# A change to a kernel

A Trainium2 kernel in Tile. Each change is traced through the code before it is run; then its result is given, and at the end why.

## The inputs

From the reference program:

~~~python
D_MODEL = 1024
BATCH = 1
SEQ = 256
DEPTH = 2
HEAD_DIM = 64
N_SB_HEADS = 12
SB_WIDTH = N_SB_HEADS * HEAD_DIM
N_MEM_HEADS = 4
MEM_WIDTH = N_MEM_HEADS * HEAD_DIM
MEM_TOKENS = 256
MIX_WIDTH = SB_WIDTH + MEM_WIDTH
POOL_WINDOWS = (2, 4, 8, 16)
N_POOL_GROUPS = len(POOL_WINDOWS)
POOL_WIDTH = SB_WIDTH
POOL_GROUP = POOL_WIDTH // N_POOL_GROUPS
D_FF = -(-8 * D_MODEL // (3 * 256)) * 256
SB_BLOCK = 128
N_A_LAYERS = DEPTH // 2
N_B_LAYERS = DEPTH - N_A_LAYERS
EPS = 1e-6
DEPTH_2 = 1
N_HEADS_A = 8
N_IDX_HEADS = 8
IDX_DIM = 32
TOPK_TOKENS = 256
N_HEADS_B = 8
N_KV_GROUPS_B = 2
HEADS_PER_GROUP = N_HEADS_B // N_KV_GROUPS_B
CMP_BLOCK = 32
CMP_STRIDE = 16
CMP_HIDDEN = 128
SLC_BLOCK = 64
N_SLC_BLOCKS = 16
WINDOW = 512
FORCED_SCORE = 1.0e4
N_BUCKETS = 32
MAX_DISTANCE = 128
D_FF_2 = 4 * D_MODEL
Q_BLOCK_A = 128
Q_BLOCK_B = 64
W_QA = N_HEADS_A * HEAD_DIM
W_KA = HEAD_DIM
W_VA = HEAD_DIM
W_QI = N_IDX_HEADS * IDX_DIM
W_KI = IDX_DIM
W_WI = N_IDX_HEADS
def setup_inputs(seed=0):
    out = dict(first_inputs(seed))
    for name, value in second_inputs(seed + 1).items():
        if name != "x":
            out[name + "_2"] = value
    return out
def setup_inputs(seed=0):
    import zlib
    import numpy as np
    out = dict(_drawn_inputs(seed))
    spreads = {}
    factors = {'mem_norm': 8.0,
     'kv_norm': 2.841,
     'b_norm_mix': 4.897,
     'norm_mix_2': 3.283,
     'cmp_pe_k_2': 8.0,
     'cmp_pe_v_2': 3.078,
     'norm_mlp_2': 3.141,
     'norm_final_2': 2.727}
    for name, (base, spread) in spreads.items():
        noise = np.random.default_rng([zlib.crc32(name.encode()), seed]).standard_normal(out[name].shape)
        drawn = base * np.exp(spread * noise) if base else spread * noise
        out[name] = __import__('jax').numpy.asarray(drawn.astype(out[name].dtype))
    for name, factor in factors.items():
        out[name] = (out[name] * factor).astype(out[name].dtype)
    return out
~~~

## The kernel

This version passes the check below. Parts that the changes do not touch are left out, as marked.

~~~python
import math
from collections import deque
import numpy as np
import concourse.bass as bass
import concourse.tile as tile
from concourse import mybir
F = mybir.dt.float32
R = mybir.dt.float32r
BF = mybir.dt.bfloat16
ACT = mybir.ActivationFunctionType
OP = mybir.AluOpType
AX = mybir.AxisListType
D = 1024
# ... lines 14 to 26 left out
GAINS = ("a_norm_mix", "mem_norm", "a_norm_ffn", "kv_norm", "b_norm_mix", "b_norm_ffn",
         "final_norm", "norm_mix_2", "norm_mlp_2")
def rows_block(w, ks, cols, kc=128):
    return [w[k * kc:(k + 1) * kc][:, cols] for k in ks]
def plan():
    units = []
    def add(name, pieces):
        n = sum(sum(c1 - c0 for c0, c1 in cs) for _, _, _, cs in pieces)
        assert n <= UNIT, (name, n)
        units.append((name, n, pieces))
    def wide(name, arr, cols, per):
        for i in range(NCH // per):
            add(f"{name}{i}", [(arr, (i * per + k) * 128, 128, cols) for k in range(per)])
    def tall(name, arr, cols):
        add(name, [(arr, k * 128, 128, cols) for k in range(NCH)])
    def deep(name, arr, rows):
        for k in rows:
            add(f"{name}{k}", [(arr, k * 128, 128, [(0, 1024)])])
    def ffn(p, gu, down):
        nb = D_FF // 256
        for b in range(nb + 1):
            if b < nb:
                wide(f"{p}_gu{b}_", gu, [(256 * b, 256 * b + 256), (D_FF + 256 * b, D_FF + 256 * b + 256)], 2)
# ... lines 50 to 53 left out
    for c in range(2):
        tall(f"a_qm{c}", "a_w_in", [(768 + 128 * c, 896 + 128 * c)])
    for c in range(2):
        tall(f"a_mk{c}", "a_w_mem_kv", [(128 * c, 128 * c + 128)])
    for u in range(2):
        add(f"a_grp{u}", [("grp", 0, 128, [(1024 * u, 1024 * u + 1024)])])
    wide("a_mv", "a_w_mem_kv", [(256, 512)], 4)
    for c in range(2):
        tall(f"b_mk{c}", "b_w_mem_kv", [(128 * c, 128 * c + 128)])
# ... lines 63 to 66 left out
    wide("b_w", "w_kv", [(1280, 1536)], 4)
    for c in range(6):
        tall(f"b_k{c}", "w_kv", [(128 * c, 128 * c + 128)])
        tall(f"b_q{c}", "b_w_q", [(128 * c, 128 * c + 128)])
    for c in range(2):
        tall(f"b_qm{c}", "b_w_q", [(768 + 128 * c, 896 + 128 * c)])
    deep("b_out", "b_w_out", range(8))
    ffn("b", "b_w_gu", "b_w_down")
    o = IN2
    kv = o["kv_b"]
# ... lines 77 to 87 stand in the diff
        tall(f"c_qb{c}", "w_in_2", qb(c))
    tall("c_kw", "w_in_2", [br(4)])
    tall("c_ka", "w_in_2", [(o["k_a"], o["k_a"] + 64)] * 2)
    for c in range(4):
        tall(f"c_qa{c}", "w_in_2", [(o["q_a"] + 128 * c, o["q_a"] + 128 * c + 128)])
    for g in (2, 3, 0, 1):
        wide(f"c_g{g}_", "w_in_2", [(o["gates"] + 512 * g, o["gates"] + 512 * g + 512)], 2)
    for x in "ba":
        for h in range(2):
            for u in range(2):
                add(f"c_br{x}{h}{u}", [("w_branch_" + x, (2 * u + k) * 128, 128, [(512 * h, 512 * h + 512)])
# ... lines 99 to 101 left out
    for b in range(nb + 1):
        if b < nb:
            wide(f"c_mi{b}_", "w_mlp_in", [(512 * b, 512 * b + 512)], 2)
# ... lines 105 to 108 left out
    tiles = []
# ... lines 110 to 115 left out
class Kernel:
    def __init__(self, tc, ins, out, units):
# ... lines 118 to 121 left out
        self.V, self.A, self.G, self.T = nc.vector, nc.scalar, nc.gpsimd, nc.tensor
# ... lines 123 to 126 left out
        self.raw, self.split = {}, {}
# ... lines 128 to 133 left out
        self.raw[i] = self.wpool.tile([128, UNIT], F, name="raw", bufs=RAW_BUFS)
        self.nc.sync.dma_start(out=self.raw[i][:, :n], in_=self.ins["weights"][i, :, :n])
    def queue_split(self):
# ... lines 137 to 140 left out
        name, n, _ = self.units[i]
# ... lines 142 to 144 left out
        def p0():
            self.A.activation(out=hi[:, :n], in_=self.raw[i][:, :n], func=ACT.Copy)
# ... lines 147 to 178 left out
    def bank(self, name, bufs=None):
        if bufs is None:
            bufs = {"mm": 2, "tr": 2}.get(name, 1)
        return self.psum.tile([128, 512], F, name=name, bufs=bufs)
# ... lines 183 to 188 left out
    def split_into(self, hi, lo, src, gain=None):
        if gain is None:
            self.A.activation(out=hi, in_=src, func=ACT.Copy)
            self.V.tensor_tensor(out=lo, in0=src, in1=hi.bitcast(F), op=OP.subtract)
        else:
            self.A.activation(out=hi, in_=src, func=ACT.Copy, scale=gain)
            self.V.scalar_tensor_tensor(out=lo, in0=src, scalar=gain, in1=hi.bitcast(F),
                                        op0=OP.mult, op1=OP.subtract)
    def new_set(self, name, chunks=8):
        return (self.sets.tile([128, chunks, 256], R, name=name + "hi"),
                self.sets.tile([128, chunks, 256], R, name=name + "lo"))
    TURN_BANKS = {(0, 0): ("tr", "tr"), (1, 0): ("acc0", "acc1"), (0, 1): ("acc2", "acc3"), (1, 1): ("tr", "tr")}
    TURN_AFTER = {(0, 0): 2, (1, 0): 3, (0, 1): 6, (1, 1): 3}
    def norm_T(self, src, t, half, sets, banks=None):
        for p, name in enumerate(banks or self.TURN_BANKS[t, half]):
            b = self.bank(name)
            ks = [4 * half + 2 * p + c for c in range(2)]
            for c, k in enumerate(ks):
                self.T.transpose(b[:, c * 128:(c + 1) * 128], src[t][:, k * 128:(k + 1) * 128], self.ident)
            for (hi, lo), gain in sets:
                for c, k in enumerate(ks):
                    self.A.activation(out=hi[:, k, t * 128:t * 128 + 128], in_=b[:, c * 128:(c + 1) * 128],
                                      func=ACT.Copy, scale=gain[:, k:k + 1])
                for c, k in enumerate(ks):
                    sl = (slice(None), k, slice(t * 128, t * 128 + 128))
                    self.V.scalar_tensor_tensor(out=lo[sl], in0=b[:, c * 128:(c + 1) * 128], scalar=gain[:, k:k + 1],
                                                in1=hi[sl].bitcast(F), op0=OP.mult, op1=OP.subtract)
    def table(self, func):
        self.A.activation(out=self.scrap, in_=self.mhalf, func=func)
    def rms(self, src, t, out):
        ss = self.small.tile([128, 2], F, name="ss", bufs=4)
        junk = self.small.tile([128, D], F, name="junk", bufs=1)
        self.A.activation(out=junk, in_=src[t], func=ACT.Square, accum_out=ss[:, 0:1])
        self.V.tensor_scalar(out=ss[:, 1:2], in0=ss[:, 0:1], scalar1=1.0 / D, scalar2=1e-6, op0=OP.mult, op1=OP.add)
        self.G.tensor_tensor(out=out[:, t:t + 1], in0=ss[:, 1:2], in1=self.mhalf, op=OP.pow)
    def spread(self, r, name):
        b = self.bank("tr")
        for t in range(2):
            self.T.transpose(b[:, t * 128:(t + 1) * 128], r[:, t:t + 1].to_broadcast([128, 128]), self.ident)
# ... lines 228 to 235 stand in the diff
            us = [self.get(f"{name}{u}") for u in range(u0, u0 + step)]
            for t in range(2):
                for j, w in enumerate(us):
                    for kk in range(per):
                        k = (u0 + j) * per + kk
                        self.mm3(ps[t][:, :n], xs, w, (slice(None), k, slice(t * 128, t * 128 + 128)),
                                 (slice(None), slice(kk * n, kk * n + n)), k == 0, k == NCH - 1)
                        if k == NCH - 1:
                            done(t, ps[t][:, :n])
                        if n > 300 or kk % 2:
                            self.tick()
                            yield
    def proj_tall(self, name, xs, done):
        w = self.get(name)
        b = self.bank("mm")
        for k in range(NCH):
            self.mm3(b[:, :256], w, xs, (slice(None), slice(k * 128, k * 128 + 128)),
                     (slice(None), k), k == 0, k == NCH - 1)
            if k == NCH - 1:
                done(b[:, :256])
            if k % 2:
                self.tick()
                yield
    def deep(self, name, ks, parts, acc, done, last=True, first=True):
        ks = list(ks)
        groups = [[k] for k in ks[:-2]] + [ks[-2:]] if last else [[k] for k in ks]
        for group in groups:
            ws = [self.get(f"{name}{k}") for k in group]
            for t in range(2):
                for h in range(2):
                    for k, w in zip(group, ws):
                        xs, kk = parts(k)
                        end = last and k == ks[-1]
                        self.mm3(acc[t][h], xs, w, (slice(None), kk, slice(t * 128, t * 128 + 128)),
                                 (slice(None), slice(h * 512, h * 512 + 512)), first and k == ks[0], end)
                        if end:
                            done(t, h, acc[t][h])
                        self.tick()
# ... lines 274 to 283 stand in the diff
                self.defer(self.TURN_AFTER[t, h], lambda: self.norm_T(self.x, t, h, sets))
            if h == 1 and tail is not None:
                self.defer(8 if t == 0 else 5, lambda: tail(t))
        return done
    def ffn(self, p, nb, nc_, up, dn, xs, r, done, kind):
        acc = None
        parts = {}
        wk = self.ffn_pool
        def act(b):
            pt = [None, None]
            def finish(t, ps):
                a = wk.tile([128, nc_ * 128], F, name="fa", bufs=3)
                s = wk.tile([128, nc_ * 128], F, name="fs", bufs=2)
                if kind == "swiglu":
                    self.A.activation(out=s, in_=ps[:, :256], func=ACT.Silu, scale=r[:, t:t + 1])
                    self.V.scalar_tensor_tensor(out=a, in0=ps[:, 256:512], scalar=r[:, t:t + 1], in1=s,
                                                op0=OP.mult, op1=OP.mult)
                else:
                    self.A.activation(out=s, in_=ps, func=ACT.Relu, scale=r[:, t:t + 1])
                    self.V.tensor_tensor(out=a, in0=s, in1=s, op=OP.mult)
# ... lines 304 to 306 left out
                def turn():
                    hi, lo = parts[b]
                    if nc_ == 2:
                        if t == 0:
                            pt[0] = self.bank("tr")
# ... lines 312 to 316 left out
                    else:
                        q = self.bank("tr")
# ... lines 319 to 324 left out
        for b in range(nb + 1):
            if b < nb:
                yield from self.proj_wide(f"{p}_{up}{b}_", xs, 512, 2, act(b))
            if b:
                if acc is None:
                    acc = self.accs()
                pb = parts.pop(b - 1)
                yield from self.deep(f"{p}_{dn}", range(nc_ * (b - 1), nc_ * b),
                                     lambda k: (pb, k - nc_ * (b - 1)), acc, done,
                                     first=b == 1, last=b == nb)
    def pipeline(self, jobs):
        n = len(jobs)
        for i in range(n + 3):
            if i < n:
                while not jobs[i][0]():
                    yield
                jobs[i][1]()
                yield
            if 0 <= i - 2 < n:
                jobs[i - 2][2]()
                yield
            if 0 <= i - 3 < n:
                jobs[i - 3][3]()
                yield
    def copy_out(self, out, src):
# ... lines 350 to 352 left out
        else:
            self.A.activation(out=out, in_=src, func=ACT.Copy)
    def mem_attention(self, pool, qT, kT, v, o_bank, finish, zbanks):
# ... lines 356 to 358 left out
        def job(n, t, hh):
            def scores():
                z = st[n] = self.bank(zbanks[n % len(zbanks)])
# ... lines 362 to 366 left out
            def weights():
                z = st[n]
                mx = self.small.tile([128, 4], F, name="mx", bufs=4)
                self.V.tensor_reduce(out=mx[:, 0:2], in_=z.rearrange("p (j s) -> p j s", j=2), axis=AX.X, op=OP.max)
                self.V.tensor_scalar(out=mx[:, 2:4], in0=mx[:, 0:2], scalar1=-1.0, scalar2=None, op0=OP.mult)
# ... lines 372 to 434 left out
                tc.tile_pool(name="keep", bufs=1) as self.keep, \
                tc.tile_pool(name="sets", bufs=1) as self.sets, \
                tc.tile_pool(name="small", bufs=1) as self.small, \
                tc.tile_pool(name="psum", bufs=1, space=bass.MemoryType.PSUM) as self.psum, \
# ... lines 439 to 445 left out
    def go(self, *gens):
        live = deque(gens)
        while live:
            g = live.popleft()
            try:
                next(g)
                live.append(g)
            except StopIteration:
                pass
    def start(self):
        nc, ins, keep = self.nc, self.ins, self.keep
# ... lines 457 to 464 left out
        self.G.affine_select(out=self.ident, in_=self.ident, pattern=[[1, 128]], base=0, channel_multiplier=-1,
                             compare_op=OP.is_equal, fill=0.0)
        self.mhalf = keep.tile([128, 1], F, name="mhalf")
# ... lines 468 to 470 left out
        self.V.tensor_copy(out=self.identb, in_=self.ident)
        strict = self.small.tile([128, 128], F, name="strict")
        self.G.memset(strict, 0.0)
        self.G.affine_select(out=strict, in_=strict, pattern=[[-1, 128]], base=0, channel_multiplier=1,
                             compare_op=OP.is_gt, fill=NEG)
        self.strict = keep.tile([128, 128], BF, name="strictb")
        self.V.tensor_copy(out=self.strict, in_=strict)
        for _ in range(RAW_BUFS - 1):
            self.load()
    def gain(self, name):
        i = GAINS.index(name) * 8
        return self.gains[:, i:i + 8]
# ... lines 483 to 493 left out
            d = self.dram.tile([16, 512], F, name="line")
# ... lines 495 to 499 left out
    def layer_a(self):
        tc, nc, ins = self.tc, self.nc, self.ins
        with tc.tile_pool(name="a", bufs=1) as pool:
            xs, ms = self.new_set("s1"), self.new_set("s2")
# ... lines 504 to 522 left out
            def u_done(c0):
                def done(t, ps):
# ... lines 525 to 544 left out
            rb = self.spread(r, "rb")
            qm = pool.tile([128, 2, 256], F, name="qm")
            def q_done(dst, scale, rb):
                def done(ps):
                    self.V.scalar_tensor_tensor(out=dst, in0=ps, scalar=scale, in1=rb, op0=OP.mult, op1=OP.mult)
                return done
# ... lines 551 to 565 left out
            mk = {l: pool.tile([128, 2, 256], F, name="mk" + l) if l == "a" else
                  self.keep.tile([128, 2, 256], F, name="mk" + l) for l in "ab"}
            mv = {l: [pool.tile([128, 256], F, name=f"mva{t}") if l == "a" else
                      self.keep.tile([128, 256], F, name=f"mvb{t}") for t in range(2)] for l in "ab"}
            self.mk, self.mv = mk, mv
            def mk_done(dst):
                def done(ps):
                    self.V.tensor_tensor(out=dst, in0=ps, in1=rmb, op=OP.mult)
                return done
            def mv_done(dst):
                def done(t, ps):
# ... lines 577 to 601 left out
            xs = self.new_set("s2")
            r = self.small.tile([128, 2], F, name="r", bufs=2)
            self.go(self.deep("a_out", range(8), lambda k: (cat, k), self.accs(),
                              self.residual([(xs, self.gain("a_norm_ffn"))], lambda t: self.rms(self.x, t, r))))
        with tc.tile_pool(name="af", bufs=1) as self.ffn_pool:
            self.xs_k, self.xs_q = self.new_set("s1"), self.new_set("s2")
            self.r = self.small.tile([128, 2], F, name="r", bufs=2)
            self.go(self.ffn("a", D_FF // 256, 2, "gu", "dn", xs, r,
                             self.residual([(self.xs_k, self.gain("kv_norm"))],
                                           lambda t: self.rms(self.x, t, self.r)), "swiglu"))
    def layer_b(self):
        tc, nc = self.tc, self.nc
        xk, xq, r = self.xs_k, self.xs_q, self.r
        with tc.tile_pool(name="b", bufs=1) as pool:
            v = [pool.tile([128, 768], F, name=f"v{t}") for t in range(2)]
            def v_done(c0):
                def done(t, ps):
                    n = ps.shape[-1]
                    self.A.activation(out=v[t][:, c0:c0 + n], in_=ps, func=ACT.Copy, scale=r[:, t:t + 1])
                return done
            n = 8
            for h in range(2):
                for t in range(2):
                    self.defer(n, lambda t=t, h=h: self.norm_T(self.x, t, h, [(xq, self.gain("b_norm_mix"))]))
                    n += 3
            self.go(self.proj_wide("b_v", xk, 512, 2, v_done(0)))
            self.go(self.proj_wide("b_w", xk, 256, 4, v_done(512)))
            rb = self.spread(r, "rb")
# ... lines 630 to 633 left out
            def projections():
                for c in range(6):
                    yield from self.proj_tall(f"b_k{c}", xk, self.q_done(kT[:, c], 1.0, rb))
                    yield from self.proj_tall(f"b_q{c}", xq, self.q_done(qT[:, c], 0.125, rb))
                    ready[0] = c + 1
                for c in range(2):
                    yield from self.proj_tall(f"b_qm{c}", xq, self.q_done(qm[:, c], 0.125, rb))
            zeros = pool.tile([128, 256], F, name="zeros")
            self.G.memset(zeros, 0.0)
            E = [pool.tile([128, 384], F, name=f"E{i}") for i in range(3)]
            for e in E:
                self.G.memset(e[:, 255:384:128], 1.0)
# ... lines 646 to 650 left out
            def job(h):
                j, rows = h // 2, 64 * (h % 2)
                def scores():
                    if ready[0] <= j:
                        return False
                    z = st[h] = self.bank(f"acc{h % 3}")
                    self.head_scores(z, qT, kT[:, j], rows, j, extra)
                    return True
                def weights():
# ... lines 660 to 662 left out
                    self.A.activation(out=nt, in_=z[:, :384], func=ACT.Sigmoid, scale=-1.0)
                    self.A.activation(out=sig, in_=z[:, :384], func=ACT.Sigmoid)
                    for a, b in ((0, 256), (256, 384)):
                        n = b - a - 1
                        self.V.tensor_tensor_scan(out=e[:, a:b - 1][:, ::-1], data0=nt[:, a + 1:b][:, ::-1],
                                                  data1=zeros[:, :n], initial=1.0, op0=OP.mult, op1=OP.add)
                    self.V.tensor_tensor(out=sig, in0=sig, in1=e, op=OP.mult)
# ... lines 670 to 672 left out
                def mix():
                    if h % 4 == 0:
                        ob[h // 4] = self.bank("acc3" if h < 8 else "mm")
# ... lines 676 to 679 left out
                    if hh == 3:
                        os = pool.tile([128, 2, 256], F, name="os", bufs=2)
                        self.A.activation(out=os, in_=o.rearrange("p (t c) -> p t c", t=2), func=ACT.Copy)
                        self.defer(2, lambda: self.feature_major(os, cat, h // 4 * 2))
                return scores, weights, turn, mix
            self.go(projections(), self.pipeline([job(h) for h in range(12)]))
            o_bank = self.bank("mm")
            self.go(self.mem_attention(pool, qm, self.mk["b"], self.mv["b"], o_bank,
                                       lambda o: self.defer(3, lambda: self.feature_major(o, cat, 6)),
                                       ["acc0", "acc1", "acc2"]))
            xs = self.new_set("s1")
            r = self.small.tile([128, 2], F, name="r", bufs=2)
            self.go(self.deep("b_out", range(8), lambda k: (cat, k), self.accs(),
# ... lines 693 to 712 stand in the diff
        tc, nc, ins = self.tc, self.nc, self.ins
        xs, r = self.xs, self.r12
        H = self.H
        with tc.tile_pool(name="c", bufs=1) as pool:
            gates = pool.tile([128, 2, 2048], F, name="gates")
            for i, x in enumerate("kv"):
                nc.gpsimd.dma_start(out=gates[:, i], in_=ins["cmp_w1_" + x])
            w2 = {x: pool.tile([128, 2, 64], F, name="w2" + x) for x in "kv"}
            pe = {x: pool.tile([128, 16], F, name="pe" + x) for x in "kv"}
            for x in "kv":
                for i in range(2):
                    nc.gpsimd.dma_start(out=w2[x][:, i], in_=ins["cmp_w2_" + x])
                nc.gpsimd.dma_start(out=pe[x], in_=ins["cmp_pe_" + x])
            hmask = pool.tile([128, 8], F, name="hmask")
            nc.gpsimd.dma_start(out=hmask, in_=ins["hmask"])
            cb = pool.tile([128, 2, 8, 16], F, name="cb")
            self.G.memset(cb, NEG)
            self.G.tensor_copy(out=cb[:, 1, :, 0:15], in_=H[:, 8:16, 0:225:16][:, :, ::-1])
            self.G.tensor_copy(out=cb[:, 0, :, 0:7], in_=H[:, 8:16, 0:97:16][:, :, ::-1])
# ... lines 732 to 738 stand in the diff
            vw = [tok[t][:, 224:352] for t in range(2)]
            rb = self.spread(r, "rb")
            sg = pool.tile([128, 2, 24], F, name="sg")
            for t in range(2):
                self.A.activation(out=sg[:, t], in_=tok[t][:, 8:32], func=ACT.Exp, scale=-1.0)
            self.V.tensor_scalar(out=sg, in0=sg, scalar1=1.0, scalar2=None, op0=OP.add)
            self.V.reciprocal(out=sg, in_=sg)
            f = {}
            for n, c in (("qi", 2), ("ki", 1), ("ks", 1), ("kw", 1), ("ka", 1), ("qb", 4)):
                f[n] = pool.tile([128, c, 256], F, name=n)
            def feat(n, c=0, scale=1.0, suffix=True):
                return self.proj_tall(f"c_{n}{c if f[n].shape[1] > 1 else ''}", xs, self.q_done(f[n][:, c], scale, rb))
            score = pool.tile([128, 384], F, name="score")
            selneg = pool.tile([128, 384], BF, name="selneg")
            zs = deque(["acc0", "acc1"])
            def index_scores():
                for h in range(8):
                    rows = slice(32 * (h % 4), 32 * (h % 4) + 32)
                    z = self.bank(zs[0])
                    zs.rotate(1)
                    q = f["qi"][rows, h // 4]
                    k = f["ki"][rows, 0]
                    tp = (32 * (h % 4), 0)
                    self.T.matmul(z[:, 0:256], q[:, 128:256], k, start=True, stop=True, tile_position=tp)
                    self.T.matmul(z[:, 256:384], q[:, 0:128], k[:, 0:128], start=True, stop=True, tile_position=tp)
                    s = pool.tile([128, 512], F, name="tmp", bufs=2)
                    self.A.activation(out=s[:, :384], in_=z[:, :384], func=ACT.Relu, scale=1.0 / 16)
                    for t, sl in ((1, slice(0, 256)), (0, slice(256, 384))):
                        if h == 0:
                            self.V.tensor_scalar(out=score[:, sl], in0=s[:, sl], scalar1=wi[t][:, h:h + 1],
                                                 scalar2=None, op0=OP.mult)
                        else:
                            self.V.scalar_tensor_tensor(out=score[:, sl], in0=s[:, sl], scalar=wi[t][:, h:h + 1],
                                                        in1=score[:, sl], op0=OP.mult, op1=OP.add)
                    yield
                for sl in (slice(128, 256), slice(256, 384)):
                    self.G.affine_select(out=score[:, sl], in_=score[:, sl], pattern=[[-1, 128]], base=0,
                                         channel_multiplier=1, compare_op=OP.is_ge, fill=NEG)
                yield
                for it in range(8):
                    for sl in (slice(0, 256), slice(256, 384)):
                        top = self.small.tile([128, 8], F, name="top", bufs=2)
                        self.V.max(out=top, in_=score[:, sl])
                        self.V.match_replace(out=score[:, sl], in_to_replace=top, in_values=score[:, sl],
                                             imm_value=TAKEN)
                        yield
                self.V.tensor_scalar(out=selneg, in0=score, scalar1=-2.0e38, scalar2=NEG, op0=OP.is_gt, op1=OP.mult)
                yield
# ... lines 787 to 789 left out
            def cmp_done(x):
                def done(ps):
                    e = ekv[:, "kv".index(x)]
                    self.V.tensor_tensor(out=e[0:64, 0, 1:257], in0=ps[0:64], in1=rb[0:64], op=OP.mult)
                    self.V.tensor_tensor(out=e[64:128, 1, 0:256], in0=ps[64:128], in1=rb[64:128], op=OP.mult)
                    nc.gpsimd.dma_start(out=e[64:128, 0, 0:256], in_=e[0:64, 0, 1:257])
                    nc.gpsimd.dma_start(out=e[0:64, 1, 1:257], in_=e[64:128, 1, 0:256])
                    blk[x] = e
                return done
            def cmp_gather(x):
                e = blk[x]
                g = blk[x] = gkv[:, "kv".index(x)]
                for i in range(2):
                    v = e[:, i, 1:257].rearrange("p (c j l) -> p c j l", j=8, l=2)[:, :, :, 0]
                    pb = pe[x][:, :, None]
                    self.V.tensor_tensor(out=g[:, 0:8, i, :], in0=v[:, 0:15].rearrange("p c j -> p j c"),
                                         in1=pb[:, 0:8].to_broadcast([128, 8, 15]), op=OP.add)
                    self.V.tensor_tensor(out=g[:, 8:16, i, :], in0=v[:, 1:16].rearrange("p c j -> p j c"),
                                         in1=pb[:, 8:16].to_broadcast([128, 8, 15]), op=OP.add)
            def cmp_hidden(x):
                b = self.bank("mm")
# ... lines 811 to 815 left out
                self.G.memset(h, 0.0)
                self.A.activation(out=h[:, :, :, 0:15],
# ... lines 818 to 821 left out
            def cmp_out():
                b = self.bank("mm")
                self.T.matmul(b[:, 0:30], w2["k"].rearrange("p i d -> p (i d)"), hid["k"][:, :, 0, 0:15],
                              start=True, stop=True)
                self.A.activation(out=kcc, in_=b[:, 0:30].rearrange("p (g c) -> p g c", g=2), func=ACT.Copy)
                b = self.bank("mm")
                self.T.matmul(b[:, 0:64], hid["v"].rearrange("p g r c -> p (g r c)"), w2["v"][:, 0],
                              start=True, stop=True)
                self.V.tensor_tensor(out=vcc, in0=b[:, None, 0:64].to_broadcast([128, 8, 64]),
                                     in1=hmask[:, :, None].to_broadcast([128, 8, 64]), op=OP.mult)
# ... lines 832 to 834 left out
            def o_close(x, banks, out, gate):
                c = self.small.tile([128, 2, 8], F, name="coef", bufs=2)
                self.V.tensor_scalar(out=c, in0=sums[x], scalar1=1e-30, scalar2=None, op0=OP.max)
                self.V.reciprocal(out=c, in_=c)
                if gate is not None:
                    self.V.tensor_tensor(out=c, in0=c, in1=sg[:, :, gate * 8:gate * 8 + 8], op=OP.mult)
                for t in range(2):
                    cbc = c[:, t, :, None].to_broadcast([128, 8, 64])
                    src = banks[t].rearrange("p (h d) -> p h d", d=64)
                    dst = out[:, t].rearrange("p (h d) -> p h d", d=64)
                    if x in "sa":
                        self.V.tensor_tensor(out=dst, in0=src, in1=cbc, op=OP.mult)
                    else:
                        tmp = pool.tile([128, 512], F, name="tmp", bufs=2)
                        self.V.tensor_tensor(out=tmp.rearrange("p (h d) -> p h d", d=64), in0=src, in1=cbc, op=OP.mult)
                        self.V.tensor_tensor(out=out[:, t], in0=out[:, t], in1=tmp, op=OP.add)
            def soft_jobs(x, q, k, v, bias0, banks, out, gate, order, extra=None):
                jobs = []
                n_last = order[-1]
                def job(n, h, rows, j, vv, bi):
                    key = (x, n)
                    def scores():
                        z = st[key] = self.bank(zs[0])
# ... lines 858 to 860 left out
                    def weights():
                        z = st[key]
                        p = st[key] = pool.tile([128, 384], F, name="pw", bufs=3)
                        mx = self.small.tile([128, 4], F, name="mx", bufs=4)
                        self.V.tensor_tensor_reduce(out=p[:, 0:256], in0=z[:, 0:256], in1=H[:, bi, ::-1],
                                                    scale=1.0, scalar=-3e38, op0=OP.add, op1=OP.max,
                                                    accum_out=mx[:, 0:1])
                        self.V.tensor_tensor_reduce(out=p[:, 256:384], in0=z[:, 256:384], in1=H[:, bi, 0:128][:, ::-1],
                                                    scale=1.0, scalar=-3e38, op0=OP.add, op1=OP.max,
                                                    accum_out=mx[:, 1:2])
                        self.V.tensor_scalar(out=mx[:, 2:4], in0=mx[:, 0:2], scalar1=-1.0, scalar2=None, op0=OP.mult)
                        self.A.activation(out=p[:, 0:256], in_=p[:, 0:256], func=ACT.Exp, bias=mx[:, 2:3],
                                          accum_out=sums[x][:, 1, h:h + 1])
                        self.A.activation(out=p[:, 256:384], in_=p[:, 256:384], func=ACT.Exp, bias=mx[:, 3:4],
                                          accum_out=sums[x][:, 0, h:h + 1])
                    def turn():
                        st[key] = self.head_turn(pool, st[key], "pt")
                    def mix():
                        if n == 0:
                            banks.extend([self.bank("acc2"), self.bank("acc3")])
                        self.head_mix(lambda t: banks[t][:, h * 64:h * 64 + 64], st[key], vv[0], vv[1])
                        if n == 7:
                            o_close(x, banks, out, gate)
# ... lines 884 to 892 left out
            def cmp_attention():
                lg = pool.tile([128, 2, 8, 16], F, name="lg")
                self.G.memset(lg, NEG)
                for g in range(2):
                    z = self.bank(zs[0])
# ... lines 898 to 900 left out
                    for t in range(2):
                        for j in range(4):
                            self.T.matmul(zv[:, t, j, 0:15], f["qb"][sl, j, t * 128:t * 128 + 128], kcc[sl, g],
                                          start=True, stop=True)
                    for t in range(2):
                        self.V.tensor_tensor(out=lg[:, t, 4 * g:4 * g + 4, 0:15], in0=zv[:, t, :, 0:15],
                                             in1=cb[:, t, 4 * g:4 * g + 4, 0:15], op=OP.add)
                    yield
# ... lines 909 to 913 left out
                self.A.activation(out=lg, in_=lg, func=ACT.Exp)
                self.V.tensor_reduce(out=sums["c"].rearrange("p t h -> p (t h)"), in_=lv, axis=AX.X, op=OP.add)
                yield
                yield
                b = self.bank("tr")
# ... lines 919 to 922 left out
                yield
                yield
                banks = [self.bank("acc2"), self.bank("acc3")]
                for t in range(2):
                    self.T.matmul(banks[t], pt[:, t * 128:t * 128 + 128], vcc.rearrange("p h d -> p (h d)"),
                                  start=True, stop=True)
                o_close("c", banks, ob, 2 - 2)
                yield
            def gate_done(g):
                def done(t, ps):
                    self.A.activation(out=gates[:, t, g * 512:g * 512 + 512], in_=ps, func=ACT.Copy,
# ... lines 934 to 946 stand in the diff
                yield from feat("ka")
                for c in range(4):
# ... lines 949 to 961 stand in the diff
                yield from cmp_attention()
                def sel(z, i):
                    sl = slice(0, 256) if i == 0 else slice(256, 384)
                    self.T.matmul(z[:, sl], self.identb, selneg[:, sl], start=False, stop=True)
# ... lines 966 to 975 stand in the diff
            for t in range(2):
                self.A.activation(out=gates[:, t], in_=gates[:, t], func=ACT.Sigmoid)
            def branch(x, half, first):
                ps = [self.bank("mm") for _ in range(2)]
                base = 0 if x == "b" else 4
                off = 1024 if x == "b" else 0
                us = [self.get(f"c_br{x}{half}{u}") for u in range(2)]
                for t in range(2):
                    for k in range(4):
                        self.mm3(ps[t], obT, us[k // 2], (slice(None), base + k, slice(t * 128, t * 128 + 128)),
                                 (slice(None), slice(k % 2 * 512, k % 2 * 512 + 512)), k == 0, k == 3)
                        if k == 3:
                            gsl = gates[:, t, off + half * 512:off + half * 512 + 512]
                            self.V.tensor_tensor(out=gsl, in0=ps[t], in1=gsl, op=OP.mult)
                            if x == "a":
                                other = gates[:, t, 1024 + half * 512:1536 + half * 512]
                                self.V.tensor_tensor(out=gsl, in0=gsl, in1=other, op=OP.add)
                        self.tick()
                        yield
            for h in range(2):
                self.go(branch("b", h, True))
# ... lines 997 to 999 left out
            mixT = self.new_set("s1")
            def mix_T(half):
                for c in (2 * half, 2 * half + 1):
                    self.feature_major(gates[:, :, c * 256:c * 256 + 256], mixT, 2 * c)
            self.go(branch("a", 0, False))
            self.defer(3, lambda: mix_T(0))
            self.go(branch("a", 1, False))
            self.flush()
            acc = self.accs()
            xs3 = self.new_set("s2")
# ... lines 1010 to 1016 stand in the diff
            nc.gpsimd.dma_start(out=wide, in_=ins["norm_final"].to_broadcast([128, D]))
            rf = self.small.tile([128, 2], F, name="r", bufs=2)
            def tail(t):
                self.rms(self.x, t, rf)
                o = pool.tile([128, D], F, name="out", bufs=2)
                self.V.scalar_tensor_tensor(out=o, in0=self.x[t], scalar=rf[:, t:t + 1], in1=wide,
                                            op0=OP.mult, op1=OP.mult)
                nc.sync.dma_start(out=self.out[t * 128:t * 128 + 128], in_=o)
            self.go(self.ffn("c", D_FF_2 // 512, 4, "mi", "mo", xs3, r3, self.residual(None, tail), "relu2"))
            self.flush()
    def beside(self, main, index, att, start):
        live = [main, index]
        n = 0
        while live:
            n += 1
            if n == start:
                live.append(att)
            for g in list(live):
                try:
                    next(g)
                except StopIteration:
                    live.remove(g)
# ... lines 1039 to 1057 left out
def kernel(**inputs):
    import concourse.bacc as bacc
    from concourse.bass_utils import run_bass_kernel_spmd
    nc, arrays = program(**inputs)
    r = run_bass_kernel_spmd(nc, [arrays], core_ids=[0])
    return r.results[0]["out"].reshape(1, S, D)
def program(**inputs):
# ... lines 1065 to 1069 left out
    for k in ("w_in", "w_branch_a", "w_branch_b", "w_mlp_in", "w_mlp_out"):
        src[{"w_in": "w_in_2"}.get(k, k)] = a[k + "_2"][0]
# ... lines 1072 to 1082 left out
    for i, (_, _, pieces) in enumerate(units):
# ... lines 1084 to 1089 left out
    vec = {k: a[k].reshape(-1) for k in ("a_norm_mix", "mem_norm", "a_norm_ffn", "kv_norm", "b_norm_mix",
                                         "b_norm_ffn", "final_norm", "norm_mix_2", "norm_mlp_2")}
    gains = np.concatenate([col(vec[k], 8) for k in GAINS] + [col(a["a_scale"].reshape(-1), 6)], axis=1)
    arrays = dict(weights=w, gains=np.ascontiguousarray(gains), x=a["x"].reshape(S, D), mem=a["mem"].reshape(S, D),
                  rel_bias=a["rel_bias_2"], final_norm=a["final_norm"].reshape(1, D),
                  norm_final=a["norm_final_2"].reshape(1, D))
# ... lines 1096 to 1102 left out
    ins = {k: nc.dram_tensor("in_" + k, v.shape, mybir.dt.from_np(v.dtype), kind="ExternalInput").ap()
           for k, v in arrays.items()}
    out = nc.dram_tensor("out", (S, D), F, kind="ExternalOutput").ap()
# ... lines 1106 to 1108 left out
~~~

## The check

Each version is built for the chip and then run in the instruction-level simulator with its race detector on. The run must end, and the outputs must be finite and agree with the reference within bounds. A version can fail by a data race, a semaphore race, a deadlock, NaN or inf, wrong values, a read of memory that it has not written, or a refusal by the build. The simulator fills memory that was never written with NaN and refuses most reads of bytes that still belong to an earlier tile. Tile gives a tile its slot at its first write; tiles of one tag take their slots in the order in which the code first writes them, while other ready work may be reordered; a deadlock over slots is found when the kernel is built.

## Change 1, to the kernel above

~~~diff
--- before.py
+++ after.py
@@ -77,11 +77,11 @@
     br = lambda i: (kv + 128 * i, kv + 128 * i + 128)
     wide("c_tok", "w_in_2", [(o["w_i"], o["w_i"] + 8), (o["g_b"], o["g_b"] + 24),
                              (o["v_a"], o["v_a"] + 64), br(3), br(5)], 2)
+    tall("c_kc", "w_in_2", [br(0)])
+    tall("c_vc", "w_in_2", [br(1)])
     for c in range(2):
         tall(f"c_qi{c}", "w_in_2", [(o["q_i"] + 128 * c, o["q_i"] + 128 * c + 128)])
     tall("c_ki", "w_in_2", [(o["k_i"], o["k_i"] + 32)] * 4)
-    tall("c_kc", "w_in_2", [br(0)])
-    tall("c_vc", "w_in_2", [br(1)])
     tall("c_ks", "w_in_2", [br(2)])
     qb = lambda c: [(o["q_b"] + 64 * c, o["q_b"] + 64 * c + 64), (o["q_b"] + 256 + 64 * c, o["q_b"] + 320 + 64 * c)]
     for c in range(4):
@@ -228,8 +228,8 @@
         o = self.small.tile([128, 256], F, name=name, bufs=2)
         self.A.activation(out=o, in_=b[:, :256], func=ACT.Copy)
         return o
-    def proj_wide(self, name, xs, n, per, done, pair=True):
-        ps = [self.bank("mm") for _ in range(2)]
+    def proj_wide(self, name, xs, n, per, done, pair=True, banks=("mm", "mm")):
+        ps = [self.bank(b) for b in banks]
         nu = NCH // per
         step = 2 if pair else 1
         for u0 in range(0, nu, step):
@@ -274,10 +274,13 @@
                         yield
     def accs(self):
         return [[self.bank(f"acc{2 * t + h}") for h in range(2)] for t in range(2)]
-    def residual(self, sets, tail=None):
+    def residual(self, sets, tail=None, scale=None):
         def done(t, h, ps):
             xs = self.x[t][:, h * 512:h * 512 + 512]
-            self.V.tensor_tensor(out=xs, in0=xs, in1=ps, op=OP.add)
+            if scale is None:
+                self.V.tensor_tensor(out=xs, in0=xs, in1=ps, op=OP.add)
+            else:
+                self.V.scalar_tensor_tensor(out=xs, in0=xs, scalar=scale[:, t:t + 1], in1=ps, op0=OP.mult, op1=OP.add)
             if (t, h) == (0, 0):
                 self.hold = self.now + 12
             if sets is not None:
@@ -693,20 +696,25 @@
                               self.residual([(xs, self.gain("b_norm_ffn"))], lambda t: self.rms(self.x, t, r))))
         with tc.tile_pool(name="bf", bufs=1) as self.ffn_pool:
             self.xs = self.new_set("s1")
-            self.r = self.small.tile([128, 2], F, name="r", bufs=2)
             self.gg = self.keep.tile([128, 8], F, name="gg")
             self.V.tensor_tensor(out=self.gg, in0=self.gain("final_norm"), in1=self.gain("norm_mix_2"), op=OP.mult)
             self.wide_gain = self.keep.tile([128, D], F, name="widegain")
             nc.gpsimd.dma_start(out=self.wide_gain, in_=self.ins["final_norm"].to_broadcast([128, D]))
-            self.r2 = self.small.tile([128, 2], F, name="r", bufs=2)
+            self.r1 = self.keep.tile([128, 2], F, name="r1")
             self.r12 = self.keep.tile([128, 2], F, name="r12")
             def tail(t):
-                self.rms(self.x, t, self.r)
-                self.V.scalar_tensor_tensor(out=self.x[t], in0=self.x[t], scalar=self.r[:, t:t + 1],
-                                            in1=self.wide_gain, op0=OP.mult, op1=OP.mult)
-                self.rms(self.x, t, self.r2)
-                self.V.tensor_tensor(out=self.r12[:, t:t + 1], in0=self.r[:, t:t + 1], in1=self.r2[:, t:t + 1],
-                                     op=OP.mult)
+                ss = self.small.tile([128, 4], F, name="ss4", bufs=2)
+                junk = self.small.tile([128, D], F, name="junk")
+                self.A.activation(out=junk, in_=self.x[t], func=ACT.Square, accum_out=ss[:, 0:1])
+                self.V.tensor_scalar(out=ss[:, 1:2], in0=ss[:, 0:1], scalar1=1.0 / D, scalar2=1e-6, op0=OP.mult, op1=OP.add)
+                self.G.tensor_tensor(out=self.r1[:, t:t + 1], in0=ss[:, 1:2], in1=self.mhalf, op=OP.pow)
+                self.V.tensor_tensor(out=self.x[t], in0=self.x[t], in1=self.wide_gain, op=OP.mult)
+                junk = self.small.tile([128, D], F, name="junk")
+                self.A.activation(out=junk, in_=self.x[t], func=ACT.Square, scale=self.r1[:, t:t + 1],
+                                  accum_out=ss[:, 2:3])
+                self.V.tensor_scalar(out=ss[:, 3:4], in0=ss[:, 2:3], scalar1=1.0 / D, scalar2=1e-6, op0=OP.mult, op1=OP.add)
+                self.G.tensor_tensor(out=self.r12[:, t:t + 1], in0=ss[:, 3:4], in1=self.mhalf, op=OP.pow)
+                self.G.tensor_tensor(out=self.r12[:, t:t + 1], in0=self.r12[:, t:t + 1], in1=self.r1[:, t:t + 1], op=OP.mult)
             self.go(self.ffn("b", D_FF // 256, 2, "gu", "dn", xs, r,
                              self.residual([(self.xs, self.gg)], tail), "swiglu"))
     def block_two(self):
@@ -732,7 +740,7 @@
             tok = [pool.tile([128, 352], F, name=f"tok{t}") for t in range(2)]
             def tok_done(t, ps):
                 self.A.activation(out=tok[t], in_=ps, func=ACT.Copy, scale=r[:, t:t + 1])
-            self.go(self.proj_wide("c_tok", xs, 352, 2, tok_done))
+            self.go(self.proj_wide("c_tok", xs, 352, 2, tok_done, banks=("acc2", "acc3")))
             wi = [tok[t][:, 0:8] for t in range(2)]
             va = [tok[t][:, 32:96] for t in range(2)]
             vs = [tok[t][:, 96:224] for t in range(2)]
@@ -934,13 +942,16 @@
                                       scale=r[:, t:t + 1])
                 return done
             def projections():
-                for c in range(4):
-                    yield from feat("qb", c, 0.125)
                 cmp_gather("k")
                 cmp_gather("v")
+                yield from feat("ks")
+                for c in range(2):
+                    yield from feat("qb", c, 0.125)
                 cmp_hidden("k")
                 cmp_hidden("v")
                 yield
+                for c in range(2, 4):
+                    yield from feat("qb", c, 0.125)
                 f["qa"] = pool.tile([128, 4, 256], F, name="qa")
                 yield from feat("kw")
                 cmp_out()
@@ -949,13 +960,11 @@
                     yield from feat("qa", c, 0.125)
                 for g in (2, 3, 0, 1):
                     yield from self.proj_wide(f"c_g{g}_", xs, 512, 2, gate_done(g))
+            self.go(self.proj_tall("c_kc", xs, cmp_done("k")))
+            self.go(self.proj_tall("c_vc", xs, cmp_done("v")))
             for c in range(2):
                 self.go(feat("qi", c))
             self.go(feat("ki"))
-            def first():
-                yield from self.proj_tall("c_kc", xs, cmp_done("k"))
-                yield from self.proj_tall("c_vc", xs, cmp_done("v"))
-                yield from feat("ks")
             def attention():
                 yield from self.pipeline(soft_jobs("s", f["qb"], f["ks"][:, 0], vs, 8, [], ob, 1, list(range(8))))
                 yield from self.pipeline(soft_jobs("w", f["qb"], f["kw"][:, 0], vw, 8, [], ob, 2, list(range(8))))
@@ -966,10 +975,7 @@
                 oa = f["oa"] = pool.tile([128, 2, 512], F, name="oa")
                 yield from self.pipeline(soft_jobs("a", f["qa"], f["ka"][:, 0], va, 0, [], oa, None, list(range(8)),
                                                    extra=sel))
-            def main():
-                yield from first()
-                yield from projections()
-            self.beside(main(), index_scores(), attention(), 28)
+            self.beside(projections(), index_scores(), attention(), 22)
             obT = (self.sets.tile([128, 8, 256], R, name="s2hi"), self.sets.tile([128, 8, 256], R, name="s2lo"))
             for c in range(2):
                 self.feature_major(ob[:, :, c * 256:c * 256 + 256], obT, 2 * c)
@@ -1010,7 +1016,7 @@
             r3 = self.small.tile([128, 2], F, name="r", bufs=2)
             self.defer(3, lambda: mix_T(1))
             self.go(self.deep("c_out", range(8), lambda k: (mixT, k), acc,
-                              self.residual([(xs3, self.gain("norm_mlp_2"))], lambda t: self.rms(self.x, t, r3))))
+                              self.residual([(xs3, self.gain("norm_mlp_2"))], lambda t: self.rms(self.x, t, r3), self.r1)))
         with tc.tile_pool(name="cf", bufs=1) as pool:
             self.ffn_pool = pool
             wide = pool.tile([128, D], F, name="widefinal")
~~~

### Trace

1. Hunks in order.
- `plan()`: units `c_kc`, `c_vc` move ahead of `c_qi0`, `c_qi1`, `c_ki`.
- `proj_wide`: new argument `banks=("mm", "mm")`, used for its two PSUM tiles.
- `residual`: new argument `scale`; the add into `self.x` can become `x*scale + ps`.
- `layer_b` tail: `self.r` and `self.r2` (tag "r") go, `self.r1` (keep, 8 bytes) comes; new tag "ss4", bufs 2; two "junk" tiles; `x` is multiplied by `wide_gain` only.
- `c_tok`: PSUM tags "acc2", "acc3" instead of "mm".
- `projections`: gathers first, then `ks`, `qb0`, `qb1`, hidden, `qb2`, `qb3`, `kw`.
- `first()` and `main()` go; `kc` and `vc` run before `qi`; the attention start moves from 28 to 22.
- `c_out`: `residual` is passed `self.r1`.

2. Do units come in the order of the gets? The plan now gives tok, kc, vc, qi0, qi1, ki, ks, qb0 to qb3, kw, ka, qa. The code gets `c_tok`, `c_kc`, `c_vc`, `c_qi0`, `c_qi1`, `c_ki`, then ks, qb0, qb1, qb2, qb3, kw, ka, qa. The two agree item by item.

3. Is the tail's algebra right? Let x be the old stream and w the final norm. `r1` = (mean x² + eps)^-0.5. Then x' = x·w is stored, and `Square` with `scale=self.r1` sums (r1·x·w)², which is the value the old second `rms` saw. `r12` = r2, then `r12 = r12 * r1`. This is the old product. The stored x lacks r1, and `c_out` restores it with `scalar=scale[:, t:t+1]`, `op0=OP.mult`, `op1=OP.add`, giving r1·x' + ps. No printed line of `block_two` reads `self.x` before that. The values agree up to rounding.

4. Do the new operands hold? The gpsimd ops read `ss`, `mhalf`, `r12` and `r1`, all SBUF. The residual's `scalar_tensor_tensor` has one PSUM tensor input, `ps`; the Trainium skill allows VectorE at most one. `ss` columns 0 to 3 are each written before being read. The two "junk" tiles share one slot, but each has a single writer and no reader, so the second waits only for the first Square. `r1` is in `keep` and outlives `layer_b`. Nothing fails here.

5. The banks of `c_tok`. `bank()` gives "mm" and "tr" 2 slots and every acc tag 1 slot. That makes 2 + 2 + 4 = 8 banks, so acc2 has exactly one slot. Who else writes acc2 near `c_tok`? `TURN_BANKS[(0, 1)] = ("acc2", "acc3")` is the transposition of `self.x[0]`, half 1, queued by the residual of ffn "b". The question is whether it comes before or after the first matmul of `c_tok`.

6. Ticks of the last `deep` of ffn "b". `nc_` = 2 and `last` is true, so there is one group of two k values. The order is t0h0, t0h1, t1h0, t1h1, with one `self.tick()` after every matmul and `done` called before the second tick of each pair. With the count at 0 when the group starts:
- `done(0,0)` at 1: `norm_T(0,0)` due at 1+2 = 3.
- `done(0,1)` at 3: `norm_T(0,1)` due at 3+6 = 9, tail(0) at 3+8 = 11.
- `done(1,0)` at 5: `norm_T(1,0)` due at 5+3 = 8.
- `done(1,1)` at 7: `norm_T(1,1)` due at 7+3 = 10, tail(1) at 12.
The group ends with tick 8. Four deferred calls are still pending: 9, 10, 11 and 12.

7. Does something empty the queue before `c_tok`? `layer_b` ends at `self.go(self.ffn("b", ...))`, directly followed by `def block_two`. The printed `go` only runs generators. From `tc, nc, ins = ...` in `block_two` to the `c_tok` line there are DMAs, memsets and copies, with no `flush` and no tick. The bodies of `tick` and `defer`, and the driver lines between the two layers, are left out. The printed delays fit a queue carried across: `layer_b` starts its own defers at `n = 8`, beyond the leftovers of ffn "a", and the final ffn calls `self.flush()` explicitly.

8. First trips of `c_tok`. `ps = [acc2 tile, acc3 tile]`, n = 352, per = 2, us = units 0 and 1.
- t=0, k=0: `self.mm3(ps[t][:, :n], ...)` writes the acc2 tile. This is its first write, so it takes the only acc2 slot. Since 352 > 300, `self.tick()` follows: tick 9.
- Tick 9 runs `norm_T(self.x, 0, 1, ...)`, which calls `self.bank("acc2")` and transposes chunks 4 and 5 into it. This tile is first written after ps[0], so it waits for ps[0] to be released.
- Ticks 10 to 12 (k=1..3) run `norm_T(1,1)` on "tr", tail(0) and tail(1).
- t=1, k=0..3 writes ps[1] in acc3, ticks 13 to 16.

9. Middle and last trips. u0 = 2, t=0, k=4 multiplies `xs[:, 4, 0:128]`. Those bytes are written only by the activation and the `scalar_tensor_tensor` inside `norm_T(0,1)`, from the acc2 transposition. ps[0] is released after `done(0, ...)` at k = 7, that is after k = 4..7 have read chunks 4 to 7. The cycle is:
- the transposition of chunks 4 and 5 needs the acc2 slot;
- the slot is held by ps[0] until `tok_done(0)`;
- `tok_done(0)` needs the k=4 matmul;
- the k=4 matmul needs chunk 4 from the transposition.
Reordering does not help, because first writes of one tag follow code order.

10. Why did the old form avoid this? `c_tok` then took two "mm" slots, which no `norm_T` uses, so acc2 was free at tick 9: its last holder, acc[1][0], had been read by `done(1,0)` at count 5. Could the call land at tick 8 instead? Only if `defer` ran a call one tick earlier than its number says. The left-out body could do that, but 6 ticks after count 3 is the plain reading. acc3 has the same shape: p=1 writes chunks 6 and 7 to acc3 after tick 9. Its first write precedes ps[1]'s at tick 13 in code, so acc3 alone does not close a cycle; acc2 does.

11. Remaining places. Attention start: `ks` takes 4 yields, `qb0` and `qb1` 8, the bare yield 1, `qb2` and `qb3` 8, which is 21. At n = 22 the main generator steps first, then the attention is appended, so all of `qb` and `ks` are written in code. `kw` finishes at 25, far ahead of the "w" jobs that follow eight "s" jobs. `cmp_gather` follows `cmp_done`, which sets `blk[x]` in the earlier `go`. `cmp_hidden` still precedes every `gate_done` that overwrites `gates`. Nothing fails here.

12. Weighing. The algebra, the unit order and the attention start close. The acc2 cycle is met when slots are assigned, on every schedule, provided no left-out line drains the deferred calls before `c_tok`. The forecast is a deadlock over the acc2 slot, found when the kernel is built.

Verdict before the run: it deadlocks (chance of passing: 14 in 100).

### Result

The version deadlocked.

~~~text
DeadlockException: Deadlock detected!
Tile raw_5516 (needed by I-5517, InstDMACopy from kernel.py::135) is waiting for a slot of tag 'raw' (without tag= or offset=, a tile's tag is its name) of pool 'w' (bufs=6); all of that tag's slots are held by raw_5245, raw_5261, raw_5281, raw_5303, raw_5338, raw_5356.
Tile acc2_5453 (needed by I-5454, InstMatmult from kernel.py::207) is waiting for a slot of tag 'acc2' (without tag= or offset=, a tile's tag is its name) of pool 'psum' (bufs=1); all of that tag's slots are held by acc2_5444.
If the tiles on a line above must be live at the same time, raise bufs= for their tag or give some of them another tag.
  line 1067, in kernel: nc, arrays = program(**inputs)
  line 1112, in program: with tile.TileContext(nc) as tc:
~~~

## Trying a fix

Step 9 found this cycle. acc2_5444 is ps[0] of `c_tok`, holding the single acc2 slot; acc2_5453, first written by the transposition I-5454, is the bank of `norm_T(0,1)`. The raw_5516 line is likely the weight stream stalled behind it. The pending transpositions must be written before `c_tok`.

~~~diff
--- before.py
+++ after.py
@@ -741,4 +741,5 @@
             def tok_done(t, ps):
                 self.A.activation(out=tok[t], in_=ps, func=ACT.Copy, scale=r[:, t:t + 1])
+            self.flush()
             self.go(self.proj_wide("c_tok", xs, 352, 2, tok_done, banks=("acc2", "acc3")))
             wi = [tok[t][:, 0:8] for t in range(2)]
~~~

With `self.flush()` first, both `norm_T` calls and both tails are written before ps[0]. Their acc2 and acc3 tiles then precede those of `c_tok`, and none of them needs a result of `c_tok`, so the cycle is gone for any order of the deferred calls. The body of `flush` is left out, but two printed places use it this way. The main risk is a second fault hidden behind the deadlock, such as the earlier writes of `ekv`, whose definition is left out. Chance of passing: 86 in 100.

The patched version passed the check.

The run confirms that the acc2 cycle is gone (simulator only, not on a chip). The patch cures it but adds more order than needed: "The pending transpositions must be written" holds only for `norm_T(0,1)`; `norm_T(1,1)` uses "tr". It gives up the interleaving, in the code, of the four calls with `c_tok`. "two printed places use it this way" overstates: the flush before `self.accs()` stands, like the patch, before new banks are taken, but the other only follows the last ffn. The body of `flush` is not printed, so that it runs the pending calls is inferred from its use and from the pass. `banks=("acc0", "acc1")` looks possible, untested.

## Why change 1 failed

By the statement of the check, tiles of one tag are first written in code order; by the message, a tile with one slot waits for the holder's release. A deferred call that supplies an operand must therefore not take its single-slot bank after a projection has taken that bank, if the projection reads the operand before it frees the bank. Before the change `c_tok` used `mm`, which no printed `norm_T` call uses, so the same late turn was harmless.

On a chip. The build stops while the instructions are being ordered, so no program exists and nothing reaches a chip.

The trace in hindsight. The forecast was right. Step 9 decided it, on the tick counts of steps 6 and 8. Recounting gives the same due ticks, 3, 9, 11, 8, 10 and 12. Step 11 is false at "then the attention is appended": `beside` appends `att` at n = 22 before the loop that steps the generators. The main generator is still stepped before it, so the conclusion on `qb` and `ks` holds. Step 7 rested on left-out bodies of `tick` and `defer` and on the unseen driver lines; the message, and the pass of the patched version with a `flush` there, bear out that the turn was still pending. The trace did not foresee the `raw` line.

To carry over. When a projection is moved to another single-slot PSUM tag, list the deferred calls still pending at its first matmul, and check whether one takes the same tag and produces an operand that the projection reads before it frees the bank.
